# Expert-value accumulation moved from diagonal matmuls to scaled rows added by PE transposes, with a transposed accumulator read back through xn

A Trainium2 kernel in raw Bass, reviewed for correctness before it was run.

## The reference

~~~python
import jax, jax.numpy as jnp
from jax import lax
import numpy as np
D_MODEL = 1024
BATCH = 1
SEQ = 256
DEPTH = 2
N_A_LAYERS = DEPTH // 2
N_B_LAYERS = DEPTH - N_A_LAYERS
HEAD_DIM = 64
MIX_WIDTH = D_MODEL
MAIN_WIDTH = 3 * MIX_WIDTH // 4
MEM_WIDTH = MIX_WIDTH // 4
CONV_CH = MAIN_WIDTH
CONV_K = 3
N_FOX_HEADS = MAIN_WIDTH // HEAD_DIM
FOX_WIDTH = N_FOX_HEADS * HEAD_DIM
N_MEM_HEADS = MEM_WIDTH // HEAD_DIM
N_MEM = 256
Q_BLOCK = 128
PEER_HEADS = 8
PEER_NKEYS = 128
PEER_N = PEER_NKEYS * PEER_NKEYS
PEER_DKEY = 256
PEER_HALF = PEER_DKEY // 2
PEER_TOPK = 16
PEER_CHUNK = 128
EPS = 1e-6
kernel_name = "yoco_shortconv_fox_memxattn_peer"
def rmsnorm(x, g):
    xf = x.astype(jnp.float32)
    y = xf * lax.rsqrt(jnp.mean(xf * xf, axis=-1, keepdims=True) + EPS)
    return (y * g.astype(jnp.float32)).astype(x.dtype)
def causal_dwconv(u, w):
    c = u.shape[-1]
    return lax.conv_general_dilated(
        u, w[:, None, :].astype(u.dtype), window_strides=(1,),
        padding=[(CONV_K - 1, 0)], dimension_numbers=("NWC", "WIO", "NWC"),
        feature_group_count=c)
def mem_attention(q, mk, mv):
    scale = HEAD_DIM ** -0.5
    logits = jnp.einsum("bshd,bmhd->bhsm", q, mk).astype(jnp.float32) * scale
    p = jax.nn.softmax(logits, axis=-1).astype(mv.dtype)
    return jnp.einsum("bhsm,bmhd->bshd", p, mv)
def fox_attention(q, k, v, logf):
    bsz, s_len, h, dh = q.shape
    scale = dh ** -0.5
    c = jnp.cumsum(logf, axis=1).transpose(0, 2, 1)
    nb = s_len // Q_BLOCK
    qb = q.reshape(bsz, nb, Q_BLOCK, h, dh).transpose(1, 0, 2, 3, 4)
    cb = c.reshape(bsz, h, nb, Q_BLOCK).transpose(2, 0, 1, 3)
    kpos = jnp.arange(s_len)
    def block(args):
        i, qi, ci = args
        logits = jnp.einsum("bqhd,bkhd->bhqk", qi, k).astype(jnp.float32) * scale
        logits = logits + ci[..., :, None] - c[:, :, None, :]
        qpos = i * Q_BLOCK + jnp.arange(Q_BLOCK)
        mask = kpos[None, :] <= qpos[:, None]
        logits = jnp.where(mask[None, None], logits, -jnp.inf)
        p = jax.nn.softmax(logits, axis=-1).astype(v.dtype)
        return jnp.einsum("bhqk,bkhd->bqhd", p, v)
    out = lax.map(block, (jnp.arange(nb), qb, cb))
    return out.transpose(1, 0, 2, 3, 4).reshape(bsz, s_len, h, dh)
def peer(xn, w_q, sub_keys, u_tab, v_tab):
    bsz, s_len, d = xn.shape
    t = bsz * s_len
    xt = xn.reshape(t, d)
    q = (xt @ w_q).reshape(t, PEER_HEADS, 2, PEER_HALF)
    s = jnp.einsum("thpd,hpnd->thpn", q, sub_keys).astype(jnp.float32)
    s1, i1 = lax.top_k(s[:, :, 0], PEER_TOPK)
    s2, i2 = lax.top_k(s[:, :, 1], PEER_TOPK)
    cand = (s1[..., :, None] + s2[..., None, :]).reshape(t, PEER_HEADS, PEER_TOPK * PEER_TOPK)
    cand_idx = (i1[..., :, None] * PEER_NKEYS + i2[..., None, :]).reshape(t, PEER_HEADS, PEER_TOPK * PEER_TOPK)
    top_s, pos = lax.top_k(cand, PEER_TOPK)
    idx = jnp.take_along_axis(cand_idx, pos, axis=-1)
    g = jax.nn.softmax(top_s, axis=-1).astype(xn.dtype)
    nc = t // PEER_CHUNK
    def chunk(args):
        xc, ic, gc = args
        u = jnp.take(u_tab, ic, axis=0)
        a = jnp.einsum("cd,chkd->chk", xc, u)
        w = gc * jax.nn.gelu(a, approximate=False)
        vv = jnp.take(v_tab, ic, axis=0)
        return jnp.einsum("chk,chkd->cd", w, vv)
    out = lax.map(chunk, (xt.reshape(nc, PEER_CHUNK, d),
                          idx.reshape(nc, PEER_CHUNK, PEER_HEADS, PEER_TOPK),
                          g.reshape(nc, PEER_CHUNK, PEER_HEADS, PEER_TOPK)))
    return out.reshape(bsz, s_len, d)
def setup_inputs(seed: int = 0) -> dict:
    key = jax.random.key(seed)
    ks = jax.random.split(key, 20)
    f32 = jnp.float32
    d = D_MODEL
    def nrm(k, shape, scale):
        return jax.random.normal(k, shape, f32) * scale
    def gain(k, shape):
        return 1.0 + 0.02 * jax.random.normal(k, shape, f32)
    return {
        "x": nrm(ks[0], (BATCH, SEQ, d), 1.0),
        "mem": nrm(ks[1], (BATCH, N_MEM, d), 1.0),
        "g_mix": gain(ks[2], (DEPTH, d)),
        "w_in_a": nrm(ks[3], (N_A_LAYERS, d, 3 * CONV_CH + MEM_WIDTH), d ** -0.5),
        "conv_w": nrm(ks[4], (N_A_LAYERS, CONV_K, CONV_CH), CONV_K ** -0.5),
        "w_in_b": nrm(ks[5], (N_B_LAYERS, d, FOX_WIDTH + MEM_WIDTH), d ** -0.5),
        "w_out": nrm(ks[6], (DEPTH, MIX_WIDTH, d), MIX_WIDTH ** -0.5),
        "g_mem": gain(ks[7], (DEPTH, d)),
        "w_mem_kv": nrm(ks[8], (DEPTH, d, 2 * MEM_WIDTH), d ** -0.5),
        "g_kv": gain(ks[9], (d,)),
        "w_kv": nrm(ks[10], (d, 2 * FOX_WIDTH + N_FOX_HEADS), d ** -0.5),
        "b_f": 2.0 + 0.1 * jax.random.normal(ks[11], (N_FOX_HEADS,), f32),
        "g_ffn": gain(ks[12], (DEPTH, d)),
        "peer_wq": nrm(ks[13], (DEPTH, d, PEER_HEADS * PEER_DKEY), d ** -0.5),
        "peer_keys": nrm(ks[14], (DEPTH, PEER_HEADS, 2, PEER_NKEYS, PEER_HALF), PEER_HALF ** -0.5),
        "peer_u": nrm(ks[15], (DEPTH, PEER_N, d), d ** -0.5),
        "peer_v": nrm(ks[16], (DEPTH, PEER_N, d), PEER_TOPK ** -0.5),
        "g_final": gain(ks[17], (d,)),
    }
def reference(x, mem, g_mix, w_in_a, conv_w, w_in_b, w_out, g_mem, w_mem_kv,
              g_kv, w_kv, b_f, g_ffn, peer_wq, peer_keys, peer_u, peer_v, g_final):
    bsz, s_len, _ = x.shape
    k_sh = v_sh = logf_sh = None
    for layer in range(DEPTH):
        if layer == N_A_LAYERS:
            hs = rmsnorm(x, g_kv)
            zkv = hs @ w_kv
            k_sh = zkv[..., :FOX_WIDTH].reshape(bsz, s_len, N_FOX_HEADS, HEAD_DIM)
            v_sh = zkv[..., FOX_WIDTH:2 * FOX_WIDTH].reshape(bsz, s_len, N_FOX_HEADS, HEAD_DIM)
            zf = zkv[..., 2 * FOX_WIDTH:].astype(jnp.float32) + b_f.astype(jnp.float32)
            logf_sh = jax.nn.log_sigmoid(zf)
        h = rmsnorm(x, g_mix[layer])
        mn = rmsnorm(mem, g_mem[layer])
        mkv = (mn @ w_mem_kv[layer]).reshape(bsz, N_MEM, 2, N_MEM_HEADS, HEAD_DIM)
        mk, mv = mkv[:, :, 0], mkv[:, :, 1]
        if layer < N_A_LAYERS:
            z = h @ w_in_a[layer]
            u = z[..., :CONV_CH]
            c_gate = z[..., CONV_CH:2 * CONV_CH]
            b_gate = z[..., 2 * CONV_CH:3 * CONV_CH]
            qm = z[..., 3 * CONV_CH:]
            y_main = b_gate * causal_dwconv(c_gate * u, conv_w[layer])
        else:
            z = h @ w_in_b[layer - N_A_LAYERS]
            qf = z[..., :FOX_WIDTH].reshape(bsz, s_len, N_FOX_HEADS, HEAD_DIM)
            qm = z[..., FOX_WIDTH:]
            y_main = fox_attention(qf, k_sh, v_sh, logf_sh).reshape(bsz, s_len, FOX_WIDTH)
        y_mem = mem_attention(qm.reshape(bsz, s_len, N_MEM_HEADS, HEAD_DIM), mk, mv)
        y_mem = y_mem.reshape(bsz, s_len, MEM_WIDTH)
        x = x + jnp.concatenate([y_main, y_mem], axis=-1) @ w_out[layer]
        x = x + peer(rmsnorm(x, g_ffn[layer]), peer_wq[layer], peer_keys[layer],
                     peer_u[layer], peer_v[layer])
    return rmsnorm(x, g_final)
_drawn_inputs = setup_inputs
def setup_inputs(seed=0):
    import zlib
    import numpy as np
    out = dict(_drawn_inputs(seed))
    spreads = {}
    factors = {'g_mem': 7.726, 'g_kv': 5.378, 'b_f': 4.577, 'g_final': 8.255, 'g_ffn': 3.56}
    for name, (base, spread) in spreads.items():
        noise = np.random.default_rng([zlib.crc32(name.encode()), seed]).standard_normal(out[name].shape)
        drawn = base * np.exp(spread * noise) if base else spread * noise
        out[name] = __import__('jax').numpy.asarray(drawn.astype(out[name].dtype))
    for name, factor in factors.items():
        out[name] = (out[name] * factor).astype(out[name].dtype)
    return out
~~~

## The kernel before

This version passed the check below.

Parts that the change does not touch are left out, as marked.

~~~python
from contextlib import ExitStack
import concourse.bass as bass
from concourse import mybir
ALU = mybir.AluOpType
ACT = mybir.ActivationFunctionType
AX = mybir.AxisListType
F32 = mybir.dt.float32
U32 = mybir.dt.uint32
P = 128
D = 1024
KD = D // P
T = 256
NCH = T // P
DH = 64
CONV = 768
NB = CONV // P
NF = CONV // DH
CONV_K = 3
PC = 256
NPAIR = D // P
HEADS = 8
TOPK = 16
NKEY = 128
EPS = 1e-6
SCALE = DH ** -0.5
LOW = -3.0e38
G = 8
GROUPS = HEADS * TOPK // G
PHASES = 4
NT = 6
NW = 5
NI = 4
WARM_UP = 15
PE_LAST = G // 2
def attention_pairs(ph):
    return list(range(NB, NPAIR)) if ph < 2 else list(range(NPAIR))
def make_schedule():
# ... lines 38 to 41 left out
    def conv(c, *parts):
        return [("in", c, int(p[1]), p[0]) for p in parts]
    def rms(*step):
        return ("rms", step)
    chunk0 = [*conv(0, "b0"), ("mem_k", 0), *conv(0, "u1"), ("in_q",), ("mem_v", 0), *attn(0, 0), *conv(0, "c1"),
# ... lines 47 to 58 left out
    side[0, 0] += [*conv(1, "c2", "b2"), ("route", 0, 1), *out(1, 0, 1)]
    side[0, 1] += [*out(1, 2, 3), rms("ffn", 1)]
    side[0, 2] += [("ffn", 1)]
    side[0, 5] += [("mem_rows", 1, 0)]
    side[0, 7] += [("mem_rows", 1, 1)]
    for h in range(2, HEADS):
        side[0, 2 * h - 3] += [("route", 0, h)]
    for h in range(HEADS):
        side[0, (2, 4, 6, 8, 10, 12, 13, 14)[h]] += [("route", 1, h)]
    side[0, 4] += [rms("mem_rows", 1, 0)]
    side[0, 6] += [rms("mem_rows", 1, 1)]
    side[0, 8] += [("mem_k", 1)]
    side[0, 10] += [("mem_v", 1)]
    side[0, 14] += [("keys", 1)]
    for ph in (2, 3):
        c = ph - 2
        mix = {g: side[ph - 1, g] for g in range(GROUPS)}
        mix[0] += [rms("norm", c)]
        mix[1] += [("norm", c), ("k", c, 0), ("k", c, 1), ("k", c, 2)]
        mix[2] += [("v", c, 0), ("v", c, 1), ("v", c, 2), ("forget", c)]
        mix[3] += [("qf", c, 0), ("qf", c, 1), ("qf", c, 2), ("qf", c, 3)]
        mix[4] += attn(ph, 0, 1, 2)
        mix[5] += attn(ph, 3, 4)
        mix[6] += attn(ph, 5, 6)
        mix[7] += attn(ph, 7, 8)
        mix[8] += attn(ph, 9) + out(ph, 0, 1, 2, 3) + [rms("ffn", ph)]
        mix[9] += [("ffn", ph)]
    for h in range(7):
        side[1, 9 + h] += [("route", 2, h)]
        side[2, 9 + h] += [("route", 3, h)]
    side[2, 0] += [("route", 2, 7)]
    side[3, 0] += [("route", 3, 7), ("final", 0)]
    return pe_start, start, side
PE_START, START, SIDE = make_schedule()
assert sorted(map(str, PE_START)) == sorted(map(str, START))
def step_tiles(step):
    kind = step[0]
    if kind == "consts":
        return [("gains",)]
    if kind == "xnorm":
        return [("xT", step[1], i) for i in range(2)]
# ... lines 100 to 107 left out
    if kind in ("mem_k", "mem_v"):
        return [("m" + kind[-1], step[1])]
    if kind == "norm":
        return [("nT", step[1], i) for i in range(2)]
    if kind in ("k", "v", "qf", "out"):
        return [step]
    if kind == "forget":
        return [("f", step[1]), ("cum", step[1])]
    if kind == "attn":
        _, ph, k = step
        n = len(attention_pairs(ph))
        return ([("lg", ph, k)] if k < n else []) + ([("pT", ph, k - 1)] if 1 <= k <= n else []) + \
               ([("y", ph, k - 2)] if k >= 2 else [])
    if kind == "ffn":
        return [("fT", step[1], i) for i in range(2)]
    if kind == "route":
        return [("q", *step[1:]), ("sc", *step[1:])]
    return []
STEPS = PE_START + [s for ph in range(PHASES) for g in range(GROUPS) for s in SIDE[ph, g]]
TILES = [t for s in STEPS for t in step_tiles(s)]
TILE = {t: n for n, t in enumerate(TILES)}
ROUTES = [s[1:] for s in STEPS if s[0] == "route"]
LAST_ROUTE = {ph: [r for r in ROUTES if r[0] == ph][-1] for ph in range(PHASES)}
def piece_of(tile):
    kind = tile[0]
    if kind == "mT":
        return "mem", tile[1]
    if kind == "key":
# ... lines 136 to 143 left out
LAST_USE = {}
# ... lines 145 to 147 left out
HELD = [("c", 0), ("b", 0), ("u", 1), ("c", 1), ("b", 1), ("u", 2), ("c", 2), ("b", 2)]
GUEST = ("q", 0, 1)
PIECES = [p for p in LAST_USE if p not in HELD and p != GUEST]
PIECE = {t: n for n, t in enumerate(PIECES)}
for _n in range(NW, len(PIECES)):
    assert TILE[LAST_USE[PIECES[_n - NW]]] < min(TILE[t] for t in TILES if piece_of(t) == PIECES[_n])
def trunk(nc, x, mem, g_mix, w_in_a, conv_w, w_in_b, w_out, g_mem, w_mem_kv, g_kv, w_kv, b_f, g_ffn,
# ... lines 155 to 157 left out
    NEXP = peer_u.shape[1]
# ... lines 159 to 178 left out
    with ExitStack() as ctx:
        def sb(name, shape, dt=F32):
            return ctx.enter_context(nc.sbuf_tensor(name, shape, dt))
        def sem(name):
            return ctx.enter_context(nc.semaphore(name))
# ... lines 184 to 188 left out
        gain_row = sb("gain_row", [P, D])
        xn = sb("xn", [P, D])
        hT = sb("hT", [P, KD, T])
        fT = sb("fT", [P, 2, KD, P])
        yT = sb("yT", [P, KD, T])
        qT = sb("qT", [P, NPAIR, P])
        qmT = qT[:, 0:4, :].rearrange("p a b -> p (a b)").rearrange("p (a b) -> p a b", a=2)
        kv_buf = sb("kv_buf", [P, 2 * NB * T])
        memT = kv_buf[:, 0:KD * T].rearrange("p (k t) -> p k t", k=KD)
        kT = kv_buf[:, 0:NB * T].rearrange("p (j t) -> p j t", j=NB)
        vals = kv_buf[:, NB * T:2 * NB * T].rearrange("p (c n) -> p c n", c=NCH)
        mkT = sb("mkT", [P, 2, T])
        mvals = sb("mvals", [P, NCH, PC])
        keysT = sb("keysT", [P, 2 * HEADS, NKEY])
        pq = sb("pq", [P, 2, 2, P])
        prob = sb("prob", [P, 2, 2, T])
        probT = sb("probT", [P, 2, 4, P])
        diag = sb("diag", [P, 2 * G, P])
        TAIL = CONV_K - 1
        conv_buf = kv_buf[:, KD * T:]
        conv_in = conv_buf[:, 0:2 * (TAIL + P)].rearrange("p (j t) -> p j t", j=2)
        conv_u = conv_buf[:, 2 * (TAIL + P):2 * (TAIL + P + T)].rearrange("p (j t) -> p j t", j=2)
        conv_tail = conv_buf[:, 2 * (TAIL + P + T):2 * (TAIL + P + T) + NB * TAIL].rearrange("p (j t) -> p j t", j=NB)
        ident = sb("ident", [P, P])
        tri8 = sb("tri8", [P, T])
        causal = sb("causal", [P, P])
        iota16 = sb("iota16", [P, TOPK])
        gainT = sb("gainT", [P, 64])
        w_f = sb("w_f", [P, KD, NF])
        b_f_row = sb("b_f_row", [P, NF])
        logf = sb("logf", [P, NCH, NF])
# ... lines 220 to 242 left out
        GM, GMEM, GKV, CW = 0, 2 * KD, 4 * KD, 5 * KD
        NROW = CW + CONV_K * NB
        acc = ctx.enter_context(nc.psum_tensor("acc", [P, D], F32))
        banks = [ctx.enter_context(nc.psum_tensor(f"tile{i}", [P, 512], F32)) for i in range(NT)]
# ... lines 247 to 253 left out
        u_landed = [sem(f"u_landed{i}") for i in range(G)]
        v_landed = [sem(f"v_landed{i}") for i in range(G)]
        consts_made = sem("consts_made")
        idx_copied = sem("idx_copied")
        gather_go = sem("gather_go")
        tile_filled = sem("tile_filled")
        tile_emptied = [sem(f"tile_emptied{i}") for i in range(NT)]
        head_filled = sem("head_filled")
        v_added = sem("v_added")
        dot_done = sem("dot_done")
        gelu_done = sem("gelu_done")
        diag_made = sem("diag_made")
        acc_read = sem("acc_read")
        dve_done = sem("dve_done")
        xn_made = sem("xn_made")
        ms_made = sem("ms_made")
        rms_made = sem("rms_made")
        xffn_made = sem("xffn_made")
        max_made = sem("max_made")
        exp_made = sem("exp_made")
        prob_made = sem("prob_made")
# ... lines 275 to 284 left out
        out_stored = sem("out_stored")
        def bank(key):
            return banks[TILE[key] % NT]
        def filled(eng, key):
            eng.wait_ge(tile_filled, TILE[key] + 1)
        def emptied(eng, key):
            eng.wait_ge(tile_emptied[TILE[key] % NT], TILE[key] // NT + 1)
        def empties(ins, key):
            ins.then_inc(tile_emptied[TILE[key] % NT], 1)
        def piece(key):
# ... lines 295 to 319 left out
        RMS = rms_calls()
        XN = {}
        for s in STEPS:
            if s[0] == "xnorm":
                XN[s] = ("xT", s[1], 1)
            elif s[0] == "mem_rows":
                XN[s] = ("mT", *s[1:], 1)
            elif s[0] == "norm":
                XN[s] = ("nT", s[1], 1)
        XNPOS = {s: n for n, s in enumerate(XN)}
        PAIRS = [(ph, k) for ph in range(PHASES) for k in range(len(attention_pairs(ph)))]
        PAIR = {p: n for n, p in enumerate(PAIRS)}
        block = ctx.enter_context(nc.Block())
        @block.sync
        def _(sp):
            for c in range(NCH):
                sp.dma_start(xres[:, c, :], x[0, P * c:P * c + P, :]).then_inc(x_landed[c], 16)
            for at, src in ((GM, g_mix.rearrange("l (k p) -> (l k) p", p=P)),
                            (GMEM, g_mem.rearrange("l (k p) -> (l k) p", p=P)),
                            (GKV, g_kv.rearrange("(k p) -> k p", p=P)),
                            (CW, conv_w[0].rearrange("t (k p) -> (t k) p", p=P))):
                sp.dma_start(diag[at:at + src.shape[0], 0, :], src).then_inc(rows_landed, 16)
            def load_gain_row(src):
                sp.dma_start(gain_row[:, :], src.partition_broadcast(P)).then_inc(gain_row_landed, 16)
            for key in LAST_USE:
                src = weight_source(key)
                dst = piece(key).rearrange("p (a b) -> p a b", a=src.shape[1])
                if key in HELD:
                    sp.dma_start(dst, src).then_inc(held_landed[HELD.index(key)], 16)
                    continue
                if key == GUEST:
                    filled(sp, ("mv", 0))
                    sp.dma_start(dst, src).then_inc(guest_landed, 16)
                    continue
                n = PIECE[key]
                if n >= NW:
                    filled(sp, LAST_USE[PIECES[n - NW]])
                sp.dma_start(dst, src).then_inc(w_landed[n % NW], 16)
                if key == ("out", 0, 0):
                    load_gain_row(g_ffn[0])
                if key == ("mem", 1):
                    sp.dma_start(w_f[:, :, :], w_kv.rearrange("(k p) n -> p k n", p=P)[:, :, 2 * CONV:])\
                      .then_inc(wf_landed, 16)
                    sp.dma_start(b_f_row[:, :], b_f.partition_broadcast(P)).then_inc(wf_landed, 16)
                if key == ("q", 0, 4):
                    sp.wait_ge(xffn_made, 2)
                    load_gain_row(g_ffn[1])
            sp.wait_ge(xffn_made, PHASES)
            load_gain_row(g_final)
            for c in range(NCH):
                sp.wait_ge(y_final, c + 1)
                sp.dma_start(out[0, P * c:P * c + P, :], xn[:, :]).then_inc(out_stored, 16)
            sp.wait_ge(out_stored, 16 * NCH)
        @block.gpsimd
        def _(pool):
            pool.memset(ident[:, :], 0.0).then_inc(consts_made, 1)
            pool.memset(tri8[:, :], -1.0 / SCALE).then_inc(consts_made, 1)
            pool.memset(causal[:, :], 0.0).then_inc(consts_made, 1)
            pool.iota(iota16[:, :], pattern=[[1, TOPK]], base=0, channel_multiplier=0,
                      allow_small_or_imprecise_dtypes=True).then_inc(consts_made, 1)
            pool.wait_ge(consts_made, 4)
            pool.affine_select(out=ident[:, :], in_=ident[:, :], compare_op=ALU.not_equal, fill=1.0, base=0,
# ... lines 382 to 395 left out
            def held_used(s):
                filled(pool, LAST_USE[HELD[s // 2]])
            def group(ph, i, j, last=False):
                q = GROUPS * ph + NI * i + j
                turn = isinstance(i, int) and NI * i + j == GROUPS - 1
                nph = ph + 1 if turn else ph
                nxt = ((j + 1) % NI) * G
                if not last:
# ... lines 404 to 407 left out
                    else:
                        src = idx_all[:, bass.ds((ph % 2) * P + (NI * i + j + 1) * G, G)]
                    pool.tensor_copy(idx_now[:, nxt:nxt + G], src).then_inc(idx_copied, 1)
                u_first = isinstance(q, int) and q == GROUPS * PHASES - 2
                if u_first:
# ... lines 413 to 430 left out
            for s in range(G):
                held_used(s)
                fetch(u_rows, u_ring, s, 0, 0, u_landed)
            for ph in range(PHASES):
                first = 0
                if ph == 0:
                    for j in range(NI):
                        group(ph, 0, j)
                    first = 1
                with pool.Fori(first, GROUPS // NI - 1) as i:
                    for j in range(NI):
                        group(ph, i, j)
                for j in range(NI):
                    group(ph, GROUPS // NI - 1, j, last=(ph == PHASES - 1 and j == NI - 1))
        @block.scalar
        def _(act):
            def group(q, par, ph, head):
                gate = gates[:, :, :].rearrange("p a n -> p (a n)")
                act.wait_ge(dot_done, G * q + G)
                act.wait_ge(gate_made[ph % 2], heads_ready(ph, head))
                act.activation(gelus[:, par * G:par * G + G], dots[:, par * G:par * G + G], ACT.Gelu)\
                   .then_inc(gelu_done, 1)
                act.wait_ge(gelu_done, q + 1)
                if not (isinstance(q, int) and q < 2):
                    act.wait_ge(v_added, G * q - G)
                col = (q % 32) * G if isinstance(q, int) else (q - 32) * G
                for s in range(G):
                    act.activation(gelus[:, par * G + s:par * G + s + 1], gelus[:, par * G + s:par * G + s + 1],
                                   ACT.Copy, scale=gate[:, col + s:col + s + 1]
                                   if isinstance(q, int) else gate[:, bass.ds(col + s, 1)])\
                       .then_inc(act_done, 1)
                act.wait_ge(act_done, G * q + G)
                for s in range(G):
                    act.activation(diag[:, par * G + s, :], ident[:, :], ACT.Copy,
                                   scale=gelus[:, par * G + s:par * G + s + 1]).then_inc(diag_made, 1)
            def root(step):
                act.wait_ge(ms_made, RMS[step] + 1)
                act.activation(stat[:, 1:2], stat[:, 0:1], ACT.Sqrt).then_inc(rms_made, 1)
            def copy_tile(key, dst, src):
                filled(act, key)
                empties(act.activation(dst, src, ACT.Copy), key)
            def side(step):
                kind = step[0]
                if kind in ("rms", "final"):
                    root(step[1] if kind == "rms" else step)
                elif kind == "keys":
                    if step[1]:
                        filled(act, ("sc", *LAST_ROUTE[1]))
                    for i in range(4):
                        copy_tile(("key", step[1], i), keysT[:, 4 * i:4 * i + 4, :],
                                  bank(("key", step[1], i))[:, :].rearrange("p (a b) -> p a b", a=4))
                elif kind == "in" and step[3] == "u":
                    _, c, j, part = step
# ... lines 484 to 505 left out
                elif kind == "forget":
                    act.wait_ge(fabs_made, step[1] + 1)
                    act.activation(fz[:, 2, :], fz[:, 1, :], ACT.Exp, scale=-1.0).then_inc(fexp_made, 1)
                elif kind == "qf":
                    _, c, i = step
# ... lines 511 to 560 left out
            act.wait_ge(consts_made, 7)
            act.activation(stat[:, 1:2], ident[:, 0:1], ACT.Sqrt).then_inc(table_loaded, 1)
            act.wait_ge(table_loaded, 1)
            for step in START:
                side(step)
            for ph in range(PHASES - 1):
                for g in range(GROUPS):
                    group(GROUPS * ph + g, g % 2, ph, g // 2)
                    for step in SIDE[ph, g]:
                        side(step)
            base = GROUPS * (PHASES - 1)
            for g in range(2):
                group(base + g, g, PHASES - 1, 0)
                for step in SIDE[PHASES - 1, g]:
                    side(step)
            with act.Fori(1, GROUPS // 2) as i:
                for par in range(2):
                    group(i * 2 + (base + par), par, PHASES - 1, i)
            root(("final", 1))
        @block.tensor
        def _(pe):
            order = iter(TILES)
            def take(key):
                assert next(order) == key, key
                n = TILE[key]
                if n >= NT:
                    pe.wait_ge(tile_emptied[n % NT], n // NT)
                return banks[n % NT]
            def done(ins):
                ins.then_inc(tile_filled, 1)
            def project(out_ap, lhs, rhs):
                for k in range(KD):
                    ins = pe.matmul(out_ap, lhs(k), rhs(k), start=(k == 0), stop=(k == KD - 1))
                return ins
            def columns_out(key, src, width):
                t = take(key)[:, 0:2 * width].rearrange("p (a b) -> p a b", a=2)
                w = piece(piece_of(key)).rearrange("p (k n) -> p k n", k=KD)
                piece_landed(pe, piece_of(key))
                for a in range(2):
                    ins = project(t[:, a, :], lambda k: w[:, k, P * a:P * a + P], src)
                done(ins)
            def tokens_out(key, src):
                t = take(key)
                w = piece(piece_of(key)).rearrange("p (k n) -> p k n", k=KD)
                piece_landed(pe, piece_of(key))
                done(project(t[:, 0:PC], src, lambda k: w[:, k, :]))
            def transposes(key, blocks):
                t = take(key)
                for i, b in enumerate(blocks):
                    ins = pe.transpose(t[:, P * i:P * i + P], b, ident[:, :])
                done(ins)
            def seed(ph):
                if ph:
                    pe.wait_ge(acc_read, ph)
                emptied(pe, ("out", ph, 3))
                for n in range(2):
                    pe.matmul(acc[:, 512 * n:512 * n + 512], ident[:, :], xres[:, ph % 2, 512 * n:512 * n + 512],
                              start=True, stop=False, skip_group_check=True)
            def group(q, par, slots=G):
                for s in range(slots):
                    pe.wait_ge(diag_made, G * q + s + 1)
                    pe.wait_ge(v_landed[s], 16 * q + 16)
                    for n in range(2):
                        ins = pe.matmul(acc[:, 512 * n:512 * n + 512], diag[:, par * G + s, :],
                                        v_ring[:, s, 512 * n:512 * n + 512], start=False, stop=False,
                                        skip_group_check=True)
                    ins.then_inc(v_added, 1)
            def side(step):
                kind = step[0]
                if kind == "consts":
                    pe.wait_ge(rows_landed, 64)
                    t = take(("gains",))
                    done(pe.transpose(t[:, 0:NROW], diag[0:NROW, 0, :], ident[0:NROW, 0:NROW]))
                    for _ in range(WARM_UP):
                        pe.transpose(acc[:, 0:P], ident[:, :], ident[:, :])
                elif kind in ("xnorm", "norm"):
                    pe.wait_ge(xn_made, XNPOS[step] + 1)
                    for i in range(2):
                        transposes(("xT" if kind == "xnorm" else "nT", step[1], i),
                                   [xn[:, P * k:P * k + P] for k in range(4 * i, 4 * i + 4)])
                elif kind == "mem_rows":
                    pe.wait_ge(xn_made, XNPOS[step] + 1)
                    for i in range(2):
                        transposes(("mT", *step[1:], i), [xn[:, P * k:P * k + P] for k in range(4 * i, 4 * i + 4)])
                elif kind == "mem_k":
                    for c in range(NCH):
                        for i in range(2):
                            emptied(pe, ("mT", step[1], c, i))
                    columns_out(("mk", step[1]), lambda k: memT[:, k, :], T)
                elif kind == "mem_v":
# ... lines 651 to 678 left out
                elif kind == "forget":
# ... lines 680 to 685 left out
                    if c:
                        pe.matmul(t[:, 0:NF], tri8[:, P:2 * P], logf[:, 0, :], start=True, stop=False)
                    done(pe.matmul(t[:, 0:NF], tri8[:, 0:P], logf[:, c, :], start=(c == 0), stop=True))
                elif kind == "qf":
                    columns_out(step, lambda k: hT[:, k, P:2 * P], P)
                elif kind == "attn":
                    attention(*step[1:])
                elif kind == "out":
                    _, ph, i = step
                    if i == 0:
                        for k in range(len(attention_pairs(ph))):
                            emptied(pe, ("y", ph, k))
                        if ph < 2:
                            for j in range(NB // 2):
                                emptied(pe, ("b", ph, j))
                    tokens_out(step, lambda k: yT[:, k, P * (ph % 2):P * (ph % 2) + P])
                elif kind == "ffn":
                    ph = step[1]
                    pe.wait_ge(xffn_made, ph + 1)
                    for i in range(2):
                        transposes(("fT", ph, i), [xffn[:, ph % 2, P * k:P * k + P] for k in range(4 * i, 4 * i + 4)])
                elif kind == "route":
                    _, ph, h = step
                    n = ROUTES.index((ph, h))
                    if h == [r[1] for r in ROUTES if r[0] == ph][0]:
                        for i in range(2):
                            emptied(pe, ("fT", ph, i))
                        for i in range(4):
                            emptied(pe, ("key", ph // 2, i))
                    columns_out(("q", ph, h), lambda k: fT[:, ph % 2, k, :], P)
                    t = take(("sc", ph, h))
                    emptied(pe, ("q", ph, h))
                    for a in range(2):
                        ins = pe.matmul(t[:, NKEY * a:NKEY * a + NKEY], pq[:, n % 2, a, :], keysT[:, 2 * h + a, :],
                                        start=True, stop=True)
                    done(ins)
            def attention(ph, k):
# ... lines 723 to 761 left out
                if k >= 2:
# ... lines 763 to 768 left out
                    for hh in range(2):
                        for sc in range(nsc):
                            values = vals[:, sc, P * j + DH * hh:P * j + DH * hh + DH] if fox else \
                                mvals[:, sc, P * (j - NB) + DH * hh:P * (j - NB) + DH * hh + DH]
                            ins = pe.matmul(t[DH * hh:DH * hh + DH, 0:P], values, probT[:, n % 2, nsc * hh + sc, :],
                                            start=(sc == 0), stop=(sc == nsc - 1))
                    done(ins)
            pe.wait_ge(consts_made, 7)
            for step in PE_START:
                side(step)
            for ph in range(PHASES - 1):
                for g in range(GROUPS):
                    for step in SIDE[ph, g]:
                        side(step)
                    if g == 0:
                        seed(ph)
                    group(GROUPS * ph + g, g % 2)
            base = GROUPS * (PHASES - 1)
            for g in range(2):
                for step in SIDE[PHASES - 1, g]:
                    side(step)
                if g == 0:
                    seed(PHASES - 1)
                group(base + g, g)
            with pe.Fori(1, GROUPS // 2 - 1) as i:
                for par in range(2):
                    group(i * 2 + (base + par), par)
            group(base + GROUPS - 2, 0)
            group(base + GROUPS - 1, 1, PE_LAST)
        @block.vector
        def _(dve):
            links = [0]
            def link(ins):
                ins.then_inc(dve_done, 1)
                links[0] += 1
                dve.wait_ge(dve_done, links[0])
            def group(q, par, ph):
                if not (isinstance(q, int) and q < 2):
                    dve.wait_ge(gelu_done, q - 1)
                for s in range(G):
                    dve.wait_ge(u_landed[s], 16 * q + 16)
                    dve.tensor_tensor_reduce(u_ring[:, s, :], u_ring[:, s, :], xffn[:, ph % 2, :], 1.0, 0.0,
                                             ALU.mult, ALU.add, dots[:, par * G + s:par * G + s + 1])\
                       .then_inc(dot_done, 1)
            def read_sum(ph):
                if ph < PHASES - 1:
                    dve.wait_ge(v_added, G * GROUPS * (ph + 1))
                    dve.tensor_copy(xres[:, ph % 2, :], acc[:, :]).then_inc(acc_read, 1)
                else:
                    dve.wait_ge(v_added, G * GROUPS * PHASES - G + PE_LAST)
                    dve.tensor_tensor(xres[:, ph % 2, :], acc[:, :], u_ring[:, 0, :], ALU.add).then_inc(acc_read, 1)
                dve.wait_ge(acc_read, ph + 1)
            def add_last():
                q = GROUPS * PHASES - 1
                dve.wait_ge(dot_done, G * q + G)
                dve.wait_ge(act_done, G * q + G)
                total = u_ring[:, 0, :]
                for s in range(PE_LAST, G):
                    dve.wait_ge(v_landed[s], 16 * q + 16)
                    w = gelus[:, G + s:G + s + 1]
                    if s == PE_LAST:
                        ins = dve.tensor_scalar(total, v_ring[:, s, :], w, None, ALU.mult)
                    else:
                        ins = dve.scalar_tensor_tensor(out=total, in0=v_ring[:, s, :], scalar=w, in1=total,
                                                       op0=ALU.mult, op1=ALU.add)
                    link(ins)
            def inverse_rms(step, src, scratch):
                link(dve.tensor_tensor_reduce(scratch, src, src, 1.0, 0.0, ALU.mult, ALU.add, stat[:, 3:4]))
                dve.tensor_scalar(stat[:, 0:1], stat[:, 3:4], 1.0 / D, EPS, ALU.mult, ALU.add).then_inc(ms_made, 1)
                dve.wait_ge(rms_made, RMS[step] + 1)
                link(dve.reciprocal(stat[:, 2:3], stat[:, 1:2]))
            def normalize(step, src):
                n = XNPOS[step]
                if n:
                    filled(dve, list(XN.values())[n - 1])
                inverse_rms(step, src, xn[:, :])
                dve.tensor_scalar(xn[:, :], src, stat[:, 2:3], None, ALU.mult).then_inc(xn_made, 1)
            def gained(key, dst, col):
                t = bank(key)[:, :].rearrange("p (a b) -> p a b", a=4)
# ... lines 848 to 872 left out
            def side(step):
# ... lines 874 to 910 left out
                elif kind == "out":
                    _, ph, i = step
                    filled(dve, step)
                    part = xres[:, ph % 2, PC * i:PC * i + PC]
                    empties(dve.tensor_tensor(part, part, bank(step)[:, 0:PC], ALU.add), step)
                elif kind == "ffn":
                    ph = step[1]
                    if ph >= 2:
                        filled(dve, ("q", *LAST_ROUTE[ph - 2]))
                    for i in range(2):
                        key = ("fT", ph, i)
                        filled(dve, key)
                        empties(dve.tensor_copy(fT[:, ph % 2, 4 * i:4 * i + 4, :],
                                                bank(key)[:, :].rearrange("p (a b) -> p a b", a=4)), key)
                elif kind == "route":
                    route(*step[1:])
                elif kind == "final":
                    finish(step[1])
            def convolve(c, j, part):
                if part == "u":
                    return
                key = (part, c, j)
                two = bank(key)[:, 0:2 * P].rearrange("p (a b) -> p a b", a=2)
                y = yT[:, 2 * j:2 * j + 2, P * c:P * c + P]
                tail = conv_tail[:, 2 * j:2 * j + 2, :]
                filled(dve, key)
                if part == "b":
                    empties(dve.tensor_tensor(y, two, y, ALU.mult), key)
                    return
                emptied(dve, ("u", c, j))
                if c:
                    dve.tensor_copy(conv_in[:, :, 0:TAIL], tail)
                empties(dve.tensor_tensor(conv_in[:, :, TAIL:], two, conv_u[:, :, P * c:P * c + P], ALU.mult), key)
                emptied(dve, key)
                if c == 0:
# ... lines 946 to 957 left out
            def forget(c):
# ... lines 959 to 977 left out
                dve.scalar_tensor_tensor(out=logf[:, c, :], in0=p, scalar=-2.0, in1=z, op0=ALU.mult,
                                         op1=ALU.add).then_inc(logf_made, 1)
                key = ("cum", c)
                filled(dve, key)
# ... lines 982 to 1014 left out
            def route(ph, h):
# ... lines 1016 to 1052 left out
                link(dve.tensor_tensor(four, four, topf[:, :, :].unsqueeze(2).to_broadcast([P, 2, TOPK, TOPK]),
                                       ALU.mult))
                link(dve.tensor_reduce(picked[:, :, :].rearrange("p a n -> p (a n)"), pick, AX.X, ALU.add))
                if ph >= 2:
                    dve.wait_ge(idx_copied, GROUPS * (ph - 1))
                at = (ph % 2) * P + TOPK * h
                dve.scalar_tensor_tensor(out=idx_all[:, at:at + TOPK], in0=picked[:, 0, :], scalar=float(NKEY),
                                         in1=picked[:, 1, :], op0=ALU.mult, op1=ALU.add).then_inc(idx_made[ph % 2], 1)
                dve.wait_ge(gexp_made, n + 1)
                link(dve.reciprocal(gstat[:, 2:3], gstat[:, 1:2]))
                if ph >= 2:
                    dve.wait_ge(diag_made, G * GROUPS * (ph - 1))
                dve.tensor_scalar(gates[:, ph % 2, TOPK * h:TOPK * h + TOPK], gexp[:, :], gstat[:, 2:3], None,
                                  ALU.mult).then_inc(gate_made[ph % 2], 1)
            def finish(c):
                if c:
                    dve.wait_ge(out_stored, 16)
                else:
                    filled(dve, ("nT", 1, 1))
                inverse_rms(("final", c), xres[:, c, :], xn[:, :])
                dve.wait_ge(gain_row_landed, 48)
                dve.scalar_tensor_tensor(out=xn[:, :], in0=xres[:, c, :], scalar=stat[:, 2:3], in1=gain_row[:, :],
                                         op0=ALU.mult, op1=ALU.mult).then_inc(y_final, 1)
            dve.wait_ge(consts_made, 7)
            for step in START:
                side(step)
            for ph in range(PHASES - 1):
                for g in range(GROUPS):
                    group(GROUPS * ph + g, g % 2, ph)
                    if g == 0 and ph:
                        read_sum(ph - 1)
                    for step in SIDE[ph, g]:
                        side(step)
            last = PHASES - 1
            base = GROUPS * last
            for g in range(2):
                group(base + g, g, last)
                if g == 0:
                    read_sum(last - 1)
                for step in SIDE[last, g]:
                    side(step)
            with dve.Fori(1, GROUPS // 2) as i:
                for par in range(2):
                    group(i * 2 + (base + par), par, last)
            add_last()
            read_sum(last)
            finish(1)
_INS = ["x", "mem", "g_mix", "w_in_a", "conv_w", "w_in_b", "w_out", "g_mem", "w_mem_kv", "g_kv", "w_kv", "b_f",
        "g_ffn", "peer_wq", "peer_keys", "peer_u", "peer_v", "g_final"]
def kernel(**inputs):
    import numpy as _np
    import concourse.bacc as _bacc
    from concourse import mybir as _mybir
    from concourse.bass_utils import run_bass_kernel_spmd as _run
    nc = _bacc.Bacc("TRN2", target_bir_lowering=False, num_devices=1)
    arrays, args = {}, []
    for name in _INS:
        a = _np.ascontiguousarray(inputs[name])
        arrays[f"in_{name}_dram"] = a
        args.append(nc.dram_tensor(f"in_{name}_dram", a.shape, _mybir.dt.from_np(a.dtype), kind="ExternalInput").ap())
    shape = inputs["x"].shape
    args.append(nc.dram_tensor("out_dram", shape, _mybir.dt.float32, kind="ExternalOutput").ap())
# ... lines 1115 to 1118 left out
~~~

## The change

The PEER value sum used to multiply each gathered row by a diagonal matrix on the tensor engine. Now the scalar engine scales the gathered rows in `v_ring` in place, and the tensor engine adds them into `acc` with float32 transposes, so `acc` holds the residual transposed. A new step `("sum", ph)` copies `acc` to `xn`, transposes it back through two PSUM tiles and stores it in `xres`. The `diag` buffer goes away, which leaves a small `rows` buffer for the gain vectors and removes the slow float32 diagonal matmuls.

~~~diff
--- before.py
+++ after.py
@@ -72,9 +72,9 @@
     side[0, 14] += [("keys", 1)]
     for ph in (2, 3):
         c = ph - 2
         mix = {g: side[ph - 1, g] for g in range(GROUPS)}
-        mix[0] += [rms("norm", c)]
+        mix[0] += [("sum", c), rms("norm", c)]
         mix[1] += [("norm", c), ("k", c, 0), ("k", c, 1), ("k", c, 2)]
         mix[2] += [("v", c, 0), ("v", c, 1), ("v", c, 2), ("forget", c)]
         mix[3] += [("qf", c, 0), ("qf", c, 1), ("qf", c, 2), ("qf", c, 3)]
         mix[4] += attn(ph, 0, 1, 2)
@@ -86,9 +86,9 @@
     for h in range(7):
         side[1, 9 + h] += [("route", 2, h)]
         side[2, 9 + h] += [("route", 3, h)]
     side[2, 0] += [("route", 2, 7)]
-    side[3, 0] += [("route", 3, 7), ("final", 0)]
+    side[3, 0] += [("route", 3, 7), ("sum", 2), ("final", 0)]
     return pe_start, start, side
 PE_START, START, SIDE = make_schedule()
 assert sorted(map(str, PE_START)) == sorted(map(str, START))
 def step_tiles(step):
@@ -121,10 +121,12 @@
     if kind == "ffn":
         return [("fT", step[1], i) for i in range(2)]
     if kind == "route":
         return [("q", *step[1:]), ("sc", *step[1:])]
+    if kind == "sum":
+        return [("xs", step[1], i) for i in range(2)]
     return []
-STEPS = PE_START + [s for ph in range(PHASES) for g in range(GROUPS) for s in SIDE[ph, g]]
+STEPS = PE_START + [s for ph in range(PHASES) for g in range(GROUPS) for s in SIDE[ph, g]] + [("sum", PHASES - 1)]
 TILES = [t for s in STEPS for t in step_tiles(s)]
 TILE = {t: n for n, t in enumerate(TILES)}
 ROUTES = [s[1:] for s in STEPS if s[0] == "route"]
 LAST_ROUTE = {ph: [r for r in ROUTES if r[0] == ph][-1] for ph in range(PHASES)}
@@ -202,9 +204,9 @@
         keysT = sb("keysT", [P, 2 * HEADS, NKEY])
         pq = sb("pq", [P, 2, 2, P])
         prob = sb("prob", [P, 2, 2, T])
         probT = sb("probT", [P, 2, 4, P])
-        diag = sb("diag", [P, 2 * G, P])
+        rows = sb("rows", [P, P])
         TAIL = CONV_K - 1
         conv_buf = kv_buf[:, KD * T:]
         conv_in = conv_buf[:, 0:2 * (TAIL + P)].rearrange("p (j t) -> p j t", j=2)
         conv_u = conv_buf[:, 2 * (TAIL + P):2 * (TAIL + P + T)].rearrange("p (j t) -> p j t", j=2)
@@ -261,9 +263,9 @@
         head_filled = sem("head_filled")
         v_added = sem("v_added")
         dot_done = sem("dot_done")
         gelu_done = sem("gelu_done")
-        diag_made = sem("diag_made")
+        v_scaled = sem("v_scaled")
         acc_read = sem("acc_read")
         dve_done = sem("dve_done")
         xn_made = sem("xn_made")
         ms_made = sem("ms_made")
@@ -337,9 +339,9 @@
             for at, src in ((GM, g_mix.rearrange("l (k p) -> (l k) p", p=P)),
                             (GMEM, g_mem.rearrange("l (k p) -> (l k) p", p=P)),
                             (GKV, g_kv.rearrange("(k p) -> k p", p=P)),
                             (CW, conv_w[0].rearrange("t (k p) -> (t k) p", p=P))):
-                sp.dma_start(diag[at:at + src.shape[0], 0, :], src).then_inc(rows_landed, 16)
+                sp.dma_start(rows[at:at + src.shape[0], :], src).then_inc(rows_landed, 16)
             def load_gain_row(src):
                 sp.dma_start(gain_row[:, :], src.partition_broadcast(P)).then_inc(gain_row_landed, 16)
             for key in LAST_USE:
                 src = weight_source(key)
@@ -443,27 +445,26 @@
                 for j in range(NI):
                     group(ph, GROUPS // NI - 1, j, last=(ph == PHASES - 1 and j == NI - 1))
         @block.scalar
         def _(act):
-            def group(q, par, ph, head):
+            def group(q, par, ph, head, slots=G):
                 gate = gates[:, :, :].rearrange("p a n -> p (a n)")
                 act.wait_ge(dot_done, G * q + G)
                 act.wait_ge(gate_made[ph % 2], heads_ready(ph, head))
                 act.activation(gelus[:, par * G:par * G + G], dots[:, par * G:par * G + G], ACT.Gelu)\
                    .then_inc(gelu_done, 1)
                 act.wait_ge(gelu_done, q + 1)
-                if not (isinstance(q, int) and q < 2):
-                    act.wait_ge(v_added, G * q - G)
                 col = (q % 32) * G if isinstance(q, int) else (q - 32) * G
                 for s in range(G):
                     act.activation(gelus[:, par * G + s:par * G + s + 1], gelus[:, par * G + s:par * G + s + 1],
                                    ACT.Copy, scale=gate[:, col + s:col + s + 1]
                                    if isinstance(q, int) else gate[:, bass.ds(col + s, 1)])\
                        .then_inc(act_done, 1)
                 act.wait_ge(act_done, G * q + G)
-                for s in range(G):
-                    act.activation(diag[:, par * G + s, :], ident[:, :], ACT.Copy,
-                                   scale=gelus[:, par * G + s:par * G + s + 1]).then_inc(diag_made, 1)
+                for s in range(slots):
+                    act.wait_ge(v_landed[s], 16 * q + 16)
+                    act.activation(v_ring[:, s, :], v_ring[:, s, :], ACT.Copy,
+                                   scale=gelus[:, par * G + s:par * G + s + 1]).then_inc(v_scaled, 1)
             def root(step):
                 act.wait_ge(ms_made, RMS[step] + 1)
                 act.activation(stat[:, 1:2], stat[:, 0:1], ACT.Sqrt).then_inc(rms_made, 1)
             def copy_tile(key, dst, src):
@@ -572,11 +573,13 @@
             for g in range(2):
                 group(base + g, g, PHASES - 1, 0)
                 for step in SIDE[PHASES - 1, g]:
                     side(step)
-            with act.Fori(1, GROUPS // 2) as i:
+            with act.Fori(1, GROUPS // 2 - 1) as i:
                 for par in range(2):
                     group(i * 2 + (base + par), par, PHASES - 1, i)
+            group(base + GROUPS - 2, 0, PHASES - 1, GROUPS // 2 - 1)
+            group(base + GROUPS - 1, 1, PHASES - 1, GROUPS // 2 - 1, PE_LAST)
             root(("final", 1))
         @block.tensor
         def _(pe):
             order = iter(TILES)
@@ -612,26 +615,24 @@
             def seed(ph):
                 if ph:
                     pe.wait_ge(acc_read, ph)
                 emptied(pe, ("out", ph, 3))
-                for n in range(2):
-                    pe.matmul(acc[:, 512 * n:512 * n + 512], ident[:, :], xres[:, ph % 2, 512 * n:512 * n + 512],
-                              start=True, stop=False, skip_group_check=True)
-            def group(q, par, slots=G):
+                for k in range(KD):
+                    pe.matmul(acc[:, P * k:P * k + P], xres[:, ph % 2, P * k:P * k + P], ident[:, :],
+                              start=(k % 4 == 0), stop=False, is_transpose=True, skip_group_check=True)
+            def group(q, slots=G):
                 for s in range(slots):
-                    pe.wait_ge(diag_made, G * q + s + 1)
-                    pe.wait_ge(v_landed[s], 16 * q + 16)
-                    for n in range(2):
-                        ins = pe.matmul(acc[:, 512 * n:512 * n + 512], diag[:, par * G + s, :],
-                                        v_ring[:, s, 512 * n:512 * n + 512], start=False, stop=False,
-                                        skip_group_check=True)
+                    pe.wait_ge(v_scaled, G * q + s + 1)
+                    for k in range(KD):
+                        ins = pe.matmul(acc[:, P * k:P * k + P], v_ring[:, s, P * k:P * k + P], ident[:, :],
+                                        start=False, stop=False, is_transpose=True, skip_group_check=True)
                     ins.then_inc(v_added, 1)
             def side(step):
                 kind = step[0]
                 if kind == "consts":
                     pe.wait_ge(rows_landed, 64)
                     t = take(("gains",))
-                    done(pe.transpose(t[:, 0:NROW], diag[0:NROW, 0, :], ident[0:NROW, 0:NROW]))
+                    done(pe.transpose(t[:, 0:NROW], rows[0:NROW, :], ident[0:NROW, 0:NROW]))
                     for _ in range(WARM_UP):
                         pe.transpose(acc[:, 0:P], ident[:, :], ident[:, :])
                 elif kind in ("xnorm", "norm"):
                     pe.wait_ge(xn_made, XNPOS[step] + 1)
@@ -698,8 +699,13 @@
                         if ph < 2:
                             for j in range(NB // 2):
                                 emptied(pe, ("b", ph, j))
                     tokens_out(step, lambda k: yT[:, k, P * (ph % 2):P * (ph % 2) + P])
+                elif kind == "sum":
+                    ph = step[1]
+                    pe.wait_ge(acc_read, ph + 1)
+                    for i in range(2):
+                        transposes(("xs", ph, i), [xn[:, P * k:P * k + P] for k in range(4 * i, 4 * i + 4)])
                 elif kind == "ffn":
                     ph = step[1]
                     pe.wait_ge(xffn_made, ph + 1)
                     for i in range(2):
@@ -781,21 +787,22 @@
                     for step in SIDE[ph, g]:
                         side(step)
                     if g == 0:
                         seed(ph)
-                    group(GROUPS * ph + g, g % 2)
+                    group(GROUPS * ph + g)
             base = GROUPS * (PHASES - 1)
             for g in range(2):
                 for step in SIDE[PHASES - 1, g]:
                     side(step)
                 if g == 0:
                     seed(PHASES - 1)
-                group(base + g, g)
+                group(base + g)
             with pe.Fori(1, GROUPS // 2 - 1) as i:
                 for par in range(2):
-                    group(i * 2 + (base + par), par)
-            group(base + GROUPS - 2, 0)
-            group(base + GROUPS - 1, 1, PE_LAST)
+                    group(i * 2 + (base + par))
+            group(base + GROUPS - 2)
+            group(base + GROUPS - 1, PE_LAST)
+            side(("sum", PHASES - 1))
         @block.vector
         def _(dve):
             links = [0]
             def link(ins):
@@ -810,15 +817,22 @@
                     dve.tensor_tensor_reduce(u_ring[:, s, :], u_ring[:, s, :], xffn[:, ph % 2, :], 1.0, 0.0,
                                              ALU.mult, ALU.add, dots[:, par * G + s:par * G + s + 1])\
                        .then_inc(dot_done, 1)
             def read_sum(ph):
-                if ph < PHASES - 1:
-                    dve.wait_ge(v_added, G * GROUPS * (ph + 1))
-                    dve.tensor_copy(xres[:, ph % 2, :], acc[:, :]).then_inc(acc_read, 1)
-                else:
-                    dve.wait_ge(v_added, G * GROUPS * PHASES - G + PE_LAST)
-                    dve.tensor_tensor(xres[:, ph % 2, :], acc[:, :], u_ring[:, 0, :], ALU.add).then_inc(acc_read, 1)
-                dve.wait_ge(acc_read, ph + 1)
+                dve.wait_ge(v_added, G * GROUPS * (ph + 1) - (0 if ph < PHASES - 1 else G - PE_LAST))
+                if ph == 1:
+                    filled(dve, ("nT", 0, 1))
+                dve.tensor_copy(xn[:, :], acc[:, :]).then_inc(acc_read, 1)
+                for i in range(2):
+                    key = ("xs", ph, i)
+                    filled(dve, key)
+                    half = xres[:, ph % 2, 512 * i:512 * i + 512]
+                    if ph < PHASES - 1:
+                        empties(dve.tensor_copy(half, bank(key)[:, :]), key)
+                    else:
+                        empties(dve.tensor_tensor(half, bank(key)[:, :], u_ring[:, 0, 512 * i:512 * i + 512], ALU.add),
+                                key)
+                    emptied(dve, key)
             def add_last():
                 q = GROUPS * PHASES - 1
                 dve.wait_ge(dot_done, G * q + G)
                 dve.wait_ge(act_done, G * q + G)
@@ -923,8 +937,10 @@
                         empties(dve.tensor_copy(fT[:, ph % 2, 4 * i:4 * i + 4, :],
                                                 bank(key)[:, :].rearrange("p (a b) -> p a b", a=4)), key)
                 elif kind == "route":
                     route(*step[1:])
+                elif kind == "sum":
+                    read_sum(step[1])
                 elif kind == "final":
                     finish(step[1])
             def convolve(c, j, part):
                 if part == "u":
@@ -1060,16 +1076,16 @@
                                          in1=picked[:, 1, :], op0=ALU.mult, op1=ALU.add).then_inc(idx_made[ph % 2], 1)
                 dve.wait_ge(gexp_made, n + 1)
                 link(dve.reciprocal(gstat[:, 2:3], gstat[:, 1:2]))
                 if ph >= 2:
-                    dve.wait_ge(diag_made, G * GROUPS * (ph - 1))
+                    dve.wait_ge(act_done, G * GROUPS * (ph - 1))
                 dve.tensor_scalar(gates[:, ph % 2, TOPK * h:TOPK * h + TOPK], gexp[:, :], gstat[:, 2:3], None,
                                   ALU.mult).then_inc(gate_made[ph % 2], 1)
             def finish(c):
                 if c:
                     dve.wait_ge(out_stored, 16)
                 else:
-                    filled(dve, ("nT", 1, 1))
+                    filled(dve, ("xs", 2, 1))
                 inverse_rms(("final", c), xres[:, c, :], xn[:, :])
                 dve.wait_ge(gain_row_landed, 48)
                 dve.scalar_tensor_tensor(out=xn[:, :], in0=xres[:, c, :], scalar=stat[:, 2:3], in1=gain_row[:, :],
                                          op0=ALU.mult, op1=ALU.mult).then_inc(y_final, 1)
@@ -1078,18 +1094,14 @@
                 side(step)
             for ph in range(PHASES - 1):
                 for g in range(GROUPS):
                     group(GROUPS * ph + g, g % 2, ph)
-                    if g == 0 and ph:
-                        read_sum(ph - 1)
                     for step in SIDE[ph, g]:
                         side(step)
             last = PHASES - 1
             base = GROUPS * last
             for g in range(2):
                 group(base + g, g, last)
-                if g == 0:
-                    read_sum(last - 1)
                 for step in SIDE[last, g]:
                     side(step)
             with dve.Fori(1, GROUPS // 2) as i:
                 for par in range(2):
~~~

## The check

The check is the build for the chip, then a run in the instruction-level simulator with its race detector on. The run must end, and the outputs must be finite and agree with the reference within bounds. The ways it can end:

A. it passes
B. a data race: two accesses to the same memory (SBUF, PSUM or DRAM) that nothing orders, a PSUM bank conflict among them
C. a semaphore race: a wait that different increments can meet, or an increment or clear that is not ordered with a wait and can change what the wait sees
D. deadlock or hang: instructions wait on each other for ever, whether the build finds the cycle, the simulator stops, or the run times out
E. NaN or inf turns up in an output or on the way
F. wrong values: finite, but they differ from the reference by more than the check allows
G. a read of memory that was never written or still holds another tile's data, or an access out of bounds
H. the build refuses the kernel: no space, an operand or instruction that the hardware rules do not allow, or a check of the builder such as low-precision accumulation
I. the chip stops the program with an error

## The review, before the run

**Value ring.**
- The gather fills `v_ring[:, s, :]`. ACT waits `act.wait_ge(v_landed[s], 16 * q + 16)`, scales in place and increments `v_scaled`.
- PE waits `v_scaled >= G*q+s+1`, transposes eight blocks and increments `v_added`, which frees the slot for the gather as before.
- ACT and PE both run 4 slots in the last group (q=63), so `v_scaled` and `v_added` end at 508. `read_sum(3)` waits 512-4 = 508.
- Slots 4 to 7 stay unscaled, and `add_last` multiplies them by `gelus` after `act_done >= 512`. Safe.

**Gates.** DVE now waits `act_done >= G*GROUPS*(ph-1)` before it rewrites gates. ACT reads a gate only in instructions that increment `act_done`. Safe.

**Loop split.** ACT runs `Fori(1, 7)`, then q=62 and q=63 as integers. The integer column `(q % 32) * G` gives 240 and 248, as `(q-32)*G` would. Safe.

**Accumulator.**
- `seed` sets start at k=0 and k=4, the first write of each 512-column bank. The other blocks find clear bits and overwrite, so all 1024 columns are written.
- Later transposes use start=False. The Trainium skill's PSUM page says only 1- and 2-byte transposes never accumulate, and that an fp32 transpose sets the written bits, so adding is plausible here. Some risk remains that the builder or simulator treats it otherwise.
- Layout: `acc` block k is [feature, token]. Transposing `xn` block k back gives [token, feature] in the right half of `xres`.

**Tiles and deadlock.**
- `xs` tiles enter `TILES` in the order PE takes them, with the final sum appended.
- At a phase turn, DVE finishes its group, waits for the previous phase's `v_added`, copies and increments `acc_read`. PE then transposes, DVE empties the tiles, and PE seeds.
- ACT's group needs DVE's dots and gates, and gathers released by PE's earlier group. No cycle found.
- `emptied(dve, key)` orders the `xres` writes before the norm.

**xn, the least trusted place.** `read_sum` is a new writer of `xn`, so every earlier reader must be finished:
- ph=0: the last readers are the `mem_rows` (1,1) transposes in side[0,7]. DVE has since waited on later `tile_filled` values in the routes. Safe.
- ph=1: `filled(dve, ("nT", 0, 1))`. Safe.
- ph=2: `route(3,7)` waits on a tile later than `nT` 1. Safe.
- The norms and `finish(0)` come after DVE has waited for both `xs` tiles. Safe.
- ph=3: the latest reader is not PE. In side[3,0], `finish(0)` writes output chunk 0 to `xn` and increments `y_final`. SP then issues `sp.dma_start(out[0, P * c:P * c + P, :], xn[:, :]).then_inc(out_stored, 16)`, which reads `xn` asynchronously.

At the end DVE runs `add_last()`, `read_sum(last)`, `finish(1)`. The only DVE wait on that store is `dve.wait_ge(out_stored, 16)` inside `finish(1)`. `read_sum(3)` already executes `dve.tensor_copy(xn[:, :], acc[:, :])` before it.

In the old code `read_sum` wrote only `xres`, so the wait in `finish(1)` came before the next write of `xn`. Now it comes after one.

The waits in `read_sum(3)` (`v_added >= 508`) and `add_last` (`dot_done`, `act_done`, `v_landed`) do not descend from the store's completion. `out_stored` is waited on only in `finish(1)` and at the end of SP. SP's own program does not help either, because nothing after the store on SP signals DVE before that point.

Fourteen or so groups lie between, so the store will have ended in time and the values would be right. No semaphore carries that fact, though, so a detector that works by ordering sees a DMA read of `xn` against an unordered DVE write. The missing line is an `out_stored` wait before the copy when ph is 3.

**Other.** `rows` holds 58 rows and replaces `diag[..., 0, :]` consistently. SBUF use falls.

Chances: A 11%, B 73%, C 2%, D 3%, E 1%, F 5%, G 1%, H 4%, I 0%.
Forecast: B

## The result

The version failed with a data race.

~~~text
RaceCondition: Single-core race (core 0)
WRITE(xn) without proper synchronization with prior op READ(xn) that updates out_stored to 16, but this WRITE only waited on out_stored >= 0. The prior op is SDMA packets on HWDGE queue of SP (qSPDynamicHW) engines 0,1,2,3,4,5,6,7,8,9,10,11,12,13,14,15 (#85 on engine 0).
Prior Instruction I-201 :  SP DMACopy wait:S[y_final]>=1 out=[dt.float32@out_dram_set:[[1024, 128], [1, 1024]]] in=[dt.float32@xn_set:[[1024, 128], [1, 1024]]] queue=qSPDynamicHW mode=Copy oob_is_err=True cce_op=AluOpType.bypass single_packet=False ant_dge_precooked=True  update:S[out_stored]+=16
Current Instruction I-14937 : DVE TensorCopy wait:S[v_added]>=508 out=[dt.float32@xn_set:[[1024, 128], [1, 1024]]] in=[dt.float32@acc_set:[[1024, 128], [1, 1024]]]  update:S[acc_read]++1
~~~

## The repair

A later version passed the same check. Against the failing version:

~~~diff
--- before.py
+++ after.py
@@ -815,18 +815,20 @@
                 for s in range(G):
                     dve.wait_ge(u_landed[s], 16 * q + 16)
                     dve.tensor_tensor_reduce(u_ring[:, s, :], u_ring[:, s, :], xffn[:, ph % 2, :], 1.0, 0.0,
                                              ALU.mult, ALU.add, dots[:, par * G + s:par * G + s + 1])\
                        .then_inc(dot_done, 1)
             def read_sum(ph):
                 dve.wait_ge(v_added, G * GROUPS * (ph + 1) - (0 if ph < PHASES - 1 else G - PE_LAST))
                 if ph == 1:
                     filled(dve, ("nT", 0, 1))
+                if ph == PHASES - 1:
+                    dve.wait_ge(out_stored, 16)
                 dve.tensor_copy(xn[:, :], acc[:, :]).then_inc(acc_read, 1)
                 for i in range(2):
                     key = ("xs", ph, i)
                     filled(dve, key)
                     half = xres[:, ph % 2, 512 * i:512 * i + 512]
                     if ph < PHASES - 1:
                         empties(dve.tensor_copy(half, bank(key)[:, :]), key)
                     else:
                         empties(dve.tensor_tensor(half, bank(key)[:, :], u_ring[:, 0, 512 * i:512 * i + 512], ALU.add),
~~~

## Why

The fault lies between `read_sum`, which the change rewrote, and the store of output chunk 0. Both use the one buffer `xn`.

In phase 3 the step list is `side[3, 0] += [("route", 3, 7), ("sum", 2), ("final", 0)]`. After its first group of that phase, DVE runs `finish(0)`, which writes the finished chunk into `xn` and increments `y_final`. SP waits for `y_final` to reach 1 and issues `sp.dma_start(out[0, P * c:P * c + P, :], xn[:, :]).then_inc(out_stored, 16)`. From then on the DMA is reading `xn`, and only `out_stored` reaching 16 says that it has finished.

DVE does not wait for that. In program order it goes on with the group for g=1, the loop `dve.Fori(1, GROUPS // 2)` (7 trips of 2 groups), `add_last()` and then `read_sum(last)`. With G = 8, GROUPS = 16 and PE_LAST = 4, the wait there is 8·16·4 − (8 − 4) = 508. The next instruction is `dve.tensor_copy(xn[:, :], acc[:, :]).then_inc(acc_read, 1)`. This is the pair in the message: the SP DMACopy that waits for `y_final` and reads `xn`, and the DVE TensorCopy with `wait:S[v_added]>=508` that writes it, with "this WRITE only waited on out_stored >= 0".

No other chain closes the gap. `v_added` counts PE's additions, `dot_done` the dot products, `act_done` the gated weights and `v_landed` the gathers. None of them descends from the store's completion. After the first store SP signals nothing to DVE: it waits for `y_final` to reach 2, which only `finish(1)` provides.

Before the change, the last `read_sum` read `acc` and `u_ring` and wrote only `xres`. The first write of `xn` after the store was then in `finish(1)`, behind `dve.wait_ge(out_stored, 16)`. The change put an `xn` write ahead of that wait and left the wait where it was.

The repair adds two lines in front of the copy: `if ph == PHASES - 1:` and `dve.wait_ge(out_stored, 16)`. The value identifies the first store, since the second cannot be issued before `finish(1)`, which is later in DVE's order. Waiting there cannot block for ever either: the first store needs `y_final` at 1, which DVE has already given, and SP's earlier wait `sp.wait_ge(xffn_made, PHASES)` concerns steps that precede phase 3.

This orders the write after the read for real, so it cures the fault and does not merely quiet the checker. The diff has no other lines. The wait inside `finish(1)` stays and is now already met when DVE reaches it.

The repaired version passed, so the float32 transposes with `start=False`, the tile order and the numerics hold in this check. The failing run does not show whether the output would have been wrong, since it stopped at the race.

## On a chip

If the store of chunk 0 were still reading `xn` when DVE copied `acc` into it, the output could silently receive accumulator data. The Trainium skill's DMA page says that the full completion count is what tells that a transfer has landed, and the failing version does not wait for that count before the copy, nor does anything else in it order the two. Fifteen groups of work lie between the store and the copy, so an actual overlap looks unlikely; no chip run is shown.

## The review in hindsight

The review forecast B and named the pair that the tool reported. The deciding step was to list, for each phase, the last reader of `xn` before the new `tensor_copy`, and not to stop at PE's transposes. For phase 3 this gave "the latest reader is not PE" and led to the store that follows `finish(0)`.

It then placed the only DVE wait on that store, `dve.wait_ge(out_stored, 16)`, after the copy in DVE's order. It checked that the waits of `read_sum(3)` and `add_last` do not descend from the store. It also separated the distance of the two events in time from an order between them, and it proposed the wait that the repair adds. The worry about fp32 accumulation through transposes was given a small share, and the repaired run bears that out in the simulator; no chip run is shown for it.

## What to carry to other kernels

When a change makes an existing buffer the scratch of a new step, list every earlier reader of that buffer for each call of the step, output DMAs included, and find the wait that covers each. A wait placed at the old first writer does not protect a new writer that comes before it in program order. A long stretch of work between a DMA and the next write is not an order: look for a wait on that DMA's own semaphore, to its full count, or for a chain that descends from such a wait.
